# A change to a kernel

A Trainium2 kernel in raw Bass. Each change is traced through the code before it is run; then its result is given, and at the end why.

## The inputs

From the reference program:

~~~python
D_MODEL = 1024
BATCH = 1
SEQ = 512
DEPTH = 2
DEC_BATCH = 8
DEC_SEQ = 8
PAST_LEN = 1024
PAGE_SIZE = 128
N_A_LAYERS = DEPTH // 2
N_B_LAYERS = DEPTH - N_A_LAYERS
D_RNN = D_MODEL
N_LRU_BLOCKS = 8
LRU_BLOCK = D_RNN // N_LRU_BLOCKS
CONV_WIDTH = 4
LRU_C = 8.0
N_HEADS = 8
HEAD_DIM = D_MODEL // (2 * N_HEADS)
V_DIM = 2 * HEAD_DIM
D_FF = 2816
ROPE_THETA = 10000.0
Q_BLOCK = 128
NORM_EPS = 1e-6
N_ADA = 9
kernel_name = "yoco_hawk_diff_attn_macaron_adaln"
~~~

The reference program's inputs, by name, type and shape:

~~~text
x_prompt: float32 [1, 512, 1024]
x_sample: float32 [8, 8, 1024]
c_prompt: float32 [1, 1024]
c_sample: float32 [8, 1024]
state_conv: float32 [1, 8, 3, 1024]
state_h: float32 [1, 8, 1024]
cache_k: float32 [80, 128, 8, 2, 64]
cache_v: float32 [80, 128, 8, 128]
page_table: int32 [8, 8]
ada_w: float32 [2, 1024, 9216]
ada_b: float32 [2, 9216]
norm_g: float32 [2, 3, 1024]
ffn_w_gu: float32 [2, 2, 1024, 5632]
ffn_w_d: float32 [2, 2, 2816, 1024]
a_w_in: float32 [1, 1024, 2048]
a_conv_w: float32 [1, 4, 1024]
a_conv_b: float32 [1, 1024]
a_w_rg: float32 [1, 8, 128, 128]
a_b_rg: float32 [1, 1024]
a_w_ig: float32 [1, 8, 128, 128]
a_b_ig: float32 [1, 1024]
a_lambda: float32 [1, 1024]
a_w_out: float32 [1, 1024, 1024]
kv_ada_w: float32 [1024, 2048]
kv_ada_b: float32 [2048]
kv_norm_g: float32 [1024]
w_kv: float32 [1024, 2048]
b_w_q: float32 [1, 1024, 1024]
b_lambda: float32 [1, 4, 64]
b_subln_g: float32 [1, 128]
b_w_o: float32 [1, 1024, 1024]
final_g: float32 [1024]
~~~

## The kernel

This version passes the check below. Parts that the changes do not touch are left out, as marked.

~~~python
from contextlib import ExitStack
import math
import numpy as np
import concourse.bass as bass
from concourse import mybir
F32 = mybir.dt.float32
F32R = mybir.dt.float32r
I32 = mybir.dt.int32
ALU = mybir.AluOpType
ACT = mybir.ActivationFunctionType
AXX = mybir.AxisListType.X
P = 128
D_MODEL = 1024
SEQ = 512
DEC_BATCH = 8
DEC_SEQ = 8
PAST_LEN = 1024
PAGE = 128
N_HEADS = 8
# ... lines 20 to 29 left out
S_TOK = DEC_BATCH * DEC_SEQ
T = SEQ + S_TOK
TH = T // 2
PB = SEQ - TH
NC_ = 1 + DEC_BATCH
N_PAGES = PAST_LEN // PAGE
# ... lines 36 to 39 left out
TCH = TC // 2
S0 = SEQ + PADS
UNIT = 8 * 256
CHUNKS = (8, 8, 6)
STRIP_ORDER = (0, 2, 4, 6, 1, 3, 5, 7)
GROUP = 4
# ... lines 46 to 72 left out
CREDITS = {"k_out0": 16, "k_out1": 16, "v_out0": 16, "v_out1": 16, "w_done": 2, "w_lo": 2, "s0_free": 2,
           "s1_free": 2,
           "res_tmp": 1, "h_lo": 2,
           "rg_conv": NCV, "rg_scan": 2 * NSC, "rg_gate": NGA, "gates_done": 2, "rope_done": 2, "v_turned": 1,
           "v_ready": 2, "p_ready": 1, "att_ready": 2, "tp_done": 1, "attT_ready": 1, "pv_done": 8, "o_evac": 1,
           "nmx_ready": 1, "kg_done": 2, "ss_full": 1, "sp_ready": 1, "c_ready": 1, "at_done": 1,
           "at_ready": 1, "pvs_done": 1, "os_picked": 1, "os_evac": 1}
def trunk(nc, consts, xT, page_table, ada_w, w_gu, w_d8, w_d6, w_in, w_gate, w_out, w_kv, w_q, w_o, k_cache, v_cache,
# ... lines 81 to 83 left out
    def stage(kind, units=0, **more):
# ... lines 85 to 98 left out
        first = 0
# ... lines 100 to 135 left out
    with ExitStack() as ctx:
# ... lines 137 to 140 left out
        raw = [sb(f"raw{j}", [P, UNIT]) for j in range(2)]
        w_hi = [sb("w_hi0", [P, 8, 256], F32R)]
        w_lo = [sb("w_lo0", [P, 8, 256], F32R)]
# ... lines 144 to 164 left out
        eps_o = small[:, 243:244]
# ... lines 166 to 184 left out
        def laid(key, below, *tensors):
            with ExitStack() as part:
                if below is not None:
                    sb("below_" + key, [P, 2 * UNIT + below], F32, part)
                for name, shape, dt in tensors:
                    region[name] = sb(name, shape, dt, part)
# ... lines 191 to 194 left out
        hh = KT * T
# ... lines 196 to 199 left out
        laid("rglru", 4 * hh, *[(n, [P, TPAD if n == "xp" else TC], F32) for n in
                                ("xp", "xc0", "xc1", "th_r", "th_i", "tau", "a", "a2", "hs", "gv", "gt", "gy0",
                                 "gy1")])
        laid("rope_out", 2 * hh, ("rk0", [P, T], F32), ("rk1", [P, T], F32), ("vraw0", [P, T], F32), ("vraw1", [P, T], F32),
             ("vt0", [P, SEQ], F32), ("vt1", [P, SEQ], F32), ("vts0", [S_TOK, P], F32), ("vts1", [S_TOK, P], F32),
             ("swapped", [P, T], F32), ("rope_a", [P, T], F32), ("rope_b", [P, T], F32))
        laid("q_out", 4 * hh, ("oT", [P, N_HEADS, T], F32), ("qbd", [P, N_HEADS * 144], F32),
             ("ks", [P, N_HEADS, S_TOK], F32), ("q_swapped", [P, T], F32), ("q_a", [P, T], F32), ("q_b", [P, T], F32))
# ... lines 208 to 216 stand in the diff
        ada, ada_pro = R["ada"], R["ada_pro"]
# ... lines 218 to 220 left out
        swapped, rope_a, rope_b = R["swapped"], R["rope_a"], R["rope_b"]
# ... lines 222 to 227 stand in the diff
        pp, att, attT = [R["pp0"], R["pp1"]], nt[0][:, 0:SEQ], nt[1][:, 0:SEQ]
        o_sq, o_rs = sg[1][:, 0:SEQ], hf[1][:, 0:SEQ]
        samples = oT[:, :, SEQ:T]
        sq_s, rs_s = [pp[0][:, m, :].rearrange("p (h s) -> p h s", h=N_HEADS) for m in range(2)]
        qbd, probs, cmat, aT = R["qbd"], R["probs"], s_tmp, rstd
        new_sc, o_rows = hf[0][:, 0:S_TOK], sg[0][:, 0:256]
        ps = ctx.enter_context(nc.psum_tensor("ps", [P, 8, 512], F32))
# ... lines 235 to 244 left out
        def seq_cols(tile, first, n, seg=SEG):
            base = tile[:, first:first + (DEC_BATCH - 1) * seg + n]
            return bass.AP(base.tensor, base.offset, [list(base.ap[0]), [seg, DEC_BATCH], [1, n]])
        ident, ones = c("ident"), c("ones")
        sems = {}
# ... lines 250 to 253 left out
        for name in ("cst_in", "x_in", "pt_in", "cond_ready", "setup_done", "setup_exp", "setup_step", "raw_full0",
# ... lines 255 to 260 left out
                     "coef_ready", "att_part", "s_small", "k_full0", "k_full1", *[f"v_full{i}" for i in range(N_PAGES)],
                     "qbd_zero", "qbd_ready", "smasked", "smax", "snmx", "srs", "so_sq", "so_ln", "so_sum",
# ... lines 263 to 269 stand in the diff
            return n + CREDITS.get(name, 0)
# ... lines 271 to 275 left out
        def _(sp):
            credit(sp, "k_out0", "k_out1", "v_out0", "v_out1")
            sp.dma_start(cst[:, 0:LATE], consts[:, 0:LATE]).then_inc(sems["cst_in"], 16)
            sp.dma_start(x[:, :, :], xT).then_inc(sems["x_in"], 16)
            def group_load(g):
                if g == 8:
                    sp.wait_ge(sems["rg_scan"], NSC * KT + CREDITS["rg_scan"])
                if g == 19:
                    sp.wait_ge(sems["ss_lo"], 1)
                    sp.wait_ge(sems["h_lo"], h_out_o + CREDITS["h_lo"])
                if g >= 2:
                    sp.wait_ge(sems["ada_done"], 1 if g == 2 else g)
# ... lines 288 to 291 left out
            def unit_load(src, row, u, j):
                sp.wait_ge(sems["w_lo"], u - 1 + CREDITS["w_lo"])
                sp.dma_start(raw[j][:, 0:src.shape[-1]], src[row]).then_inc(sems[f"raw_full{j}"], 16)
                if u == 1:
                    sp.dma_start(cst[:, LATE:N_CONST], consts[:, LATE:N_CONST]).then_inc(sems["cst_late"], 16)
                    sp.dma_start(pt_sb[:, :], page_table).then_inc(sems["pt_in"], 16)
# ... lines 298 to 301 left out
            def page_of(b, p, cache):
                return sp.value_load(pt_sb[0:1, bass.ds(b * N_PAGES + p, 1)], min_val=0,
                                     max_val=cache.shape[0] - 1)
            def k_load(b, g):
                pages = [page_of(b, 4 * g + p, k_cache) for p in range(4)]
                sp.wait_ge(sems["kg_done"], 2 * (b - 1) + g + 1 + CREDITS["kg_done"])
                for p in range(4):
                    sp.dma_start(kr[g][:, p, :, :], k_cache[bass.ds(pages[p], 1)].rearrange(
# ... lines 310 to 318 stand in the diff
                if h >= 2:
                    sp.wait_ge(sems["pv_done"], 4 * (h - 1) + CREDITS["pv_done"])
                sp.dma_start(kh[j][:, :], kT_out[h, :, 0:SEQ]).then_inc(sems[f"kh_full{j}"], 16)
                sp.dma_start(vh[j][:, :, :], v_prompt[h]).then_inc(sems[f"vh_full{j}"], 16)
            for s in plan:
                u0 = s["u"]
                if s["units"]:
                    for i in range(s.get("loaded", 0) // 2, s["units"] // 2):
                        for j in range(2):
                            unit_load(s["src"], s["row"] + 2 * i + j, u0 + 2 * i + j, j)
                            if s["kind"] == "q" and (i, j) == (1, 0):
                                sp.wait_ge(sems["pt_in"], 16)
                                sp.wait_ge(sems["ada_done"], N_MOD_TILES // 8 - 1)
                                sp.wait_ge(sems["w_done"], u0 + CREDITS["w_done"])
                                for g in range(2):
                                    k_load(0, g)
                                for r in range(2):
                                    sp.wait_ge(sems[f"k_out{r}"], 16 * 4 + CREDITS[f"k_out{r}"])
                                    sp.wait_ge(sems[f"v_out{r}"], 16 * 8 + CREDITS[f"v_out{r}"])
                                sp.dma_start(ks[:, :, :], kT_out[:, :, SEQ:T].rearrange("h p s -> p h s"))\
                                    .then_inc(sems["s_small"], 16)
                                sp.dma_start(vs[:, :, :], v_sample.rearrange("h s e -> s h e"))\
                                    .then_inc(sems["s_small"], 16)
# ... lines 342 to 357 stand in the diff
                                k_load(n + 2, g)
                        if n == 2:
# ... lines 360 to 366 stand in the diff
                if s["kind"] == "kv":
                    sp.wait_ge(sems["rg_conv"], NCV * KT + CREDITS["rg_conv"])
                    sp.wait_ge(sems["rg_scan"], NSC * KT + CREDITS["rg_scan"])
                    sp.dma_start(conv_out, conv_sb[:, :, :, :]).then_inc(sems["state_out"], 16)
                    sp.dma_start(h_out, h_sb[:, :, :]).then_inc(sems["state_out"], 16)
                if s["kind"] == "final":
                    for n in range(2):
                        for k in (0, 4):
                            sp.wait_ge(sems["y_ready"], 8 * n + k + 4)
                            sp.dma_start(yT[k:k + 4, :, TH * n:TH * n + TH].rearrange("k p t -> p k t"),
                                         y[:, k:k + 4, TH * n:TH * n + TH]).then_inc(sems["out_y"], 16)
                    sp.wait_ge(sems["state_out"], 32)
                    sp.wait_ge(sems["out_y"], 64)
        @block.tensor
        def _(pe):
            credit(pe, "os_picked", "w_done", "gates_done", "v_turned", "tp_done", "pv_done", "kg_done",
                   "ss_full", "at_done", "pvs_done")
            def ada_burst(g):
# ... lines 385 to 388 left out
                for k in range(KT):
                    for t in range(GROUP):
                        mm = pe.matmul(ps[32 * t:32 * t + 32, 4 + g % 2, 0:256], act_c[:, k, :], tile[:, t, k, :],
                                       start=(k == 0), stop=(k == KT - 1))
                mm.then_inc(sems["ada_done"], 1)
            def ada_turn(g):
                pe.wait_ge(sems["ada_rows"], g + 1)
                for t in range(2):
                    at = 256 + GROUP * NC_ * t
# ... lines 398 to 407 stand in the diff
                        for r in (rhs_hi, rhs_lo):
                            pe.matmul(ps[:, 2 * s + n, 0:TH], whi, r[:, k, TH * n:TH * n + TH],
                                      start=(k == 0 and r is rhs_hi), stop=False)
                    for n in range(2):
                        mm = pe.matmul(ps[:, 2 * s + n, 0:TH], wlo, rhs_hi[:, k, TH * n:TH * n + TH],
                                       start=False, stop=(k == k_tiles - 1))
                mm.then_inc(sems[done], 1)
            def part(j, t, n, k, rhs_hi, rhs_lo, k_tiles, bank=None):
# ... lines 416 to 421 left out
            def first_unit(u, j, norm, sums):
                pe.wait_ge(sems["w_lo"], u + 1 + CREDITS["w_lo"])
# ... lines 424 to 427 left out
                for n in range(2):
                    if n == 1:
                        pe.wait_ge(sems["norm_s"], norm + 1)
                    for k in range(KT):
                        pe.wait_ge(sems["norm_lo"], 16 * norm + 8 * n + k + 1)
                        end = n == 1 and k == KT - 1
                        for t in range(2):
                            mm = part(j, t, n, k, hh_hi, hh_lo, KT)
                            if end:
                                mm.then_inc(sems["w_done" if t else "out0_full"], 1)
# ... lines 438 to 441 left out
                pe.wait_ge(sems["w_lo"], u + 1 + CREDITS["w_lo"])
# ... lines 443 to 449 left out
                            pe.wait_ge(sems["w_lo"], u + 2 + CREDITS["w_lo"])
# ... lines 451 to 465 left out
                                    mm.then_inc(sems["w_done" if t else "out0_full"], 1)
# ... lines 467 to 474 left out
            def unit_with_sums(u, j, kt, st):
                pe.wait_ge(sems["w_lo"], u + 1 + CREDITS["w_lo"])
# ... lines 477 to 479 left out
                for n in range(2):
                    for k in range(kt):
                        mm = part(j, 1, n, k, h_hi, h_lo, kt)
                        if n == 1 and k == kt - 2:
                            acc_sums(st)
                    mm.then_inc(sems["w_done" if n else "half_full"], 1)
                last_sums(st, 0)
            def unit_by_k(u, j, first):
                pe.wait_ge(sems["w_lo"], u + 1 + CREDITS["w_lo"])
                pe.wait_ge(sems["s0_free"], u + CREDITS["s0_free"])
                pe.wait_ge(sems["s1_free"], u + CREDITS["s1_free"])
                for k in range(KT):
                    pe.wait_ge(sems["h_lo"], first + k + 1 + CREDITS["h_lo"])
                    for t in range(2):
                        for n in range(2):
                            mm = part(j, t, n, k, h_hi, h_lo, KT)
                        if k == KT - 1:
                            mm.then_inc(sems["w_done" if t else "out0_full"], 1)
            def products_by_half(j, first):
                for n in range(2):
                    if n == 1:
                        pe.wait_ge(sems["ss_lo"], 1)
                    for k in range(KT):
                        if n == 0:
                            pe.wait_ge(sems["h_lo"], first + k + 1 + CREDITS["h_lo"])
                        whi, wlo = w_hi[j][:, k, 0:P], w_lo[j][:, k, 0:P]
                        for w, r in ((whi, h_hi), (whi, h_lo), (wlo, h_hi)):
# ... lines 507 to 513 stand in the diff
                    products_by_half(j, first)
                else:
                    tile_products(j, 0, rhs_hi, rhs_lo, 0, k_tiles, ready if j == 0 else None, first, "out0_full")
                if u in BURSTS:
                    ada_burst(BURSTS[u])
# ... lines 519 to 525 stand in the diff
                pe.wait_ge(sems["sq_sum"], 8 * st + 8)
                for n in range(2):
                    pe.matmul(ps[:, 6 + n, 0:TH], ones, rstd[:, TH * n:TH * n + TH], start=True, stop=False)
            def last_sums(st, n):
                pe.wait_ge(sems["sq_last"], 2 * st + n + 1)
                pe.matmul(ps[:, 6 + n, 0:TH], ones, sg[1][:, TH * n:TH * n + TH], start=False, stop=True)\
                    .then_inc(sems["sums_full"], 1)
            def turn_v(u, m):
                pe.wait_ge(sems["s1_free"], u + 1 + CREDITS["s1_free"])
                pe.wait_ge(sems["v_ready"], m + CREDITS["v_ready"])
                raw_v = vraw[m % 2]
                for b in range(4):
                    pe.transpose(ps[:, 6, P * b:P * b + P], raw_v[:, P * b:P * b + P], ident)
                pe.transpose(ps[0:S_TOK, 7, 0:P], raw_v[:, SEQ:T], ident).then_inc(sems["v_turned"], 1)
# ... lines 540 to 547 left out
            for s in plan:
                u0, norm = s["u"], s["norm"] - 1
                sums = s["stat"] - 1
                if s["kind"] == "rglru":
# ... lines 552 to 563 left out
                    for i in range(0, KT // 2 - 1):
                        for j in range(2):
                            unit(u0 + 2 * i + j + 1, 1 - j, hh_hi, hh_lo, KT, None, 0,
                                 between=lambda: gates(2 * i + j, j, i))
                    unit(u0 + KT - 1, 1, hh_hi, hh_lo, KT, None, 0, between=lambda: gates(KT - 2, 0, KT // 2 - 1))
                    gates(KT - 1, 1, KT // 2 - 1)
                if s["kind"] in ("up", "kv", "q"):
                    after_kv = s["kind"] == "up" and s["rope"] == N_HEADS and s["row"] == 0
                    for m in range(s["units"]):
                        u, j = u0 + m, m % 2
                        if u in pairs:
                            first_pair(u, norm, 0 if after_kv else sums,
                                       between=(lambda: turn_v(u0 - 1, KT - 1)) if after_kv else None)
                        elif u - 1 in pairs:
                            continue
                        elif s["kind"] == "kv" and m == KT - 1:
                            pe.wait_ge(sems["w_lo"], u + 1 + CREDITS["w_lo"])
                            pe.wait_ge(sems["s0_free"], u + CREDITS["s0_free"])
                            pe.wait_ge(sems["s1_free"], u + CREDITS["s1_free"])
                            for k in range(KT):
                                for t in range(2):
                                    for n in range(2):
                                        mm = part(j, t, n, k, hh_hi, hh_lo, KT)
                                    if k == KT - 1 and t == 0:
                                        mm.then_inc(sems["out0_full"], 1)
                                mm.then_inc(sems["w_done" if k == KT - 1 else "hh_free"], 1)
                                if k == 1:
# ... lines 591 to 597 stand in the diff
                        kt = s["k"]
                        if s["sums"] and m == s["units"] - 1:
# ... lines 600 to 602 left out
                        else:
                            unit(u0 + m, m % 2, h_hi, h_lo, kt, "h_lo", h_all - kt, by_half=("loaded" in s and m == 0))
                    if s["last"]:
                        last_sums(s["stat"], 1)
                if s["kind"] == "attention":
                    def scores(i, j, t):
                        n = P * (i + 1)
                        pe.wait_ge(sems["p_ready"], t + CREDITS["p_ready"])
                        for m in range(2):
                            rows = slice(64 * m, 64 * m + 64)
                            mm = pe.matmul(ps[:, 4 + m, 0:n], oT[rows, t // 4, P * i:P * i + P], kh[j][rows, 0:n],
# ... lines 614 to 621 stand in the diff
                            mm = pe.transpose(ps[:, 6, P * b:P * b + P], att[:, P * b:P * b + P], ident)
                        mm.then_inc(sems["tp_done"], 1)
                    def weigh(h, i, j, t):
                        pe.wait_ge(sems["attT_ready"], t + 1 + CREDITS["attT_ready"])
# ... lines 626 to 633 stand in the diff
                        mm.then_inc(sems["pv_done"], 1)
                    def page_scores(b, g):
# ... lines 636 to 641 stand in the diff
                                           qbd[:, P * h + strip.start:P * h + strip.stop], kr[g][:, :, h, :],
                                           start=(h % 2 == 0), stop=(h % 2 == 1))
                        mm.then_inc(sems["kg_done"], 1)
                    def new_scores(b, t):
                        pe.wait_ge(sems["attT_ready"], t + CREDITS["attT_ready"])
                        for h in STRIP_ORDER:
                            strip = slice(32 * (h // 2), 32 * (h // 2) + 32)
                            mm = pe.matmul(ps[strip, 6, 0:S_TOK], qbd[:, P * h + strip.start:P * h + strip.stop],
                                           ks[:, h, :], start=(h % 2 == 0), stop=(h % 2 == 1))
                        mm.then_inc(sems["ss_full"], 1)
                    def sample_turn(b):
                        pe.wait_ge(sems["c_ready"], b + 1 + CREDITS["c_ready"])
                        pe.wait_ge(sems["os_evac"], b + CREDITS["os_evac"])
                        for p in range(N_PAGES):
                            pe.matmul(ps[:, 3, S_TOK * p:S_TOK * p + S_TOK], probs[:, PAGE * p:PAGE * p + PAGE],
                                      cmat, start=True, stop=True)
                        pe.matmul(ps[0:S_TOK, 2, 0:S_TOK], probs[:, PAST_LEN:PAST_LEN + S_TOK], cmat,
                                  start=True, stop=True).then_inc(sems["at_done"], 1)
                    def page_outputs(b, g):
                        if g == 0:
                            pe.wait_ge(sems["at_ready"], b + 1 + CREDITS["at_ready"])
                        for p in range(4 * g, 4 * g + 4):
                            pe.wait_ge(sems[f"v_full{p}"], 16 * b + 16)
# ... lines 665 to 671 stand in the diff
                                at = PAST_LEN // 2 + 16 * q
                                mm = pe.matmul(ps[32 * q:32 * q + 16, 2, 0:256], aT[0:S_TOK, at:at + 16],
                                               vs[:, 2 * q:2 * q + 2, :].rearrange("s h e -> s (h e)"),
                                               start=False, stop=True)
                            mm.then_inc(sems["pvs_done"], 1)
                    def pick(b):
                        pe.wait_ge(sems["os_rows"], b + 1)
                        picks = ident.rearrange("p (q c) -> p q c", c=32)
                        for t in range(2):
                            mm = pe.matmul(ps[:, 3, 0:S_TOK].rearrange("p (q h s) -> p q h s", q=4, h=2)[:, :, t, :],
                                           o_rows[:, P * t:P * t + P], picks[:, :, 8 * t:8 * t + 8],
                                           start=True, stop=True)
                        mm.then_inc(sems["os_picked"], 1)
                    def scores_ahead(t):
                        n, i = t // 4, t % 4
                        if i == 0:
                            pe.wait_ge(sems[f"kh_full{n % 2}"], 16 * (n // 2) + 16)
                        scores(i, n % 2, t)
# ... lines 690 to 715 stand in the diff
                    pe.wait_ge(sems["s_small"], 32)
                    for g in range(2):
                        page_scores(0, g)
                    new_scores(0, 0)
# ... lines 720 to 725 stand in the diff
                        .then_inc(sems["ss_sum"], 1)
        @block.scalar
        def _(act):
            credit(act, "rg_gate", "p_ready", "attT_ready", "sp_ready", "at_ready")
            def split_unit(u, j):
                act.wait_ge(sems[f"raw_full{j}"], 16 * (u[0] + 1))
                act.wait_ge(sems["w_done"], u[1] - 1 + CREDITS["w_done"])
                act.activation(w_hi[j][:, :, :].rearrange("p k n -> p (k n)"), raw[j][:, :], ACT.Copy)\
                   .then_inc(sems["w_hi"], 1)
            def split_half(u, j, half):
                if half == 0:
                    act.wait_ge(sems[f"raw_full{j}"], 16 * (u // 2 + 1))
                    act.wait_ge(sems["w_done"], u - 1 + CREDITS["w_done"])
                part = slice(4 * half, 4 * half + 4)
                cols = slice(4 * 256 * half, 4 * 256 * half + 4 * 256)
                done = act.activation(w_hi[j][:, part, :].rearrange("p k n -> p (k n)"), raw[j][:, cols], ACT.Copy)
                if half == 1:
                    done.then_inc(sems["w_hi"], 1)
# ... lines 744 to 782 left out
                        act.wait_ge(sems["w_done"], s["u"] + CREDITS["w_done"])
# ... lines 784 to 809 left out
                        act.wait_ge(sems["w_done" if t else "out0_full"], count("w_done" if t else "out0_full", u + m + 1))
# ... lines 811 to 818 left out
                        act.wait_ge(sems["w_done"], u + m + 1 + CREDITS["w_done"])
# ... lines 820 to 846 left out
            for at, s in enumerate(plan):
# ... lines 848 to 927 left out
                        act.wait_ge(sems["w_done"], u + 1 + CREDITS["w_done"])
# ... lines 929 to 1011 left out
                                act.wait_ge(sems["w_done"], u + 1 + CREDITS["w_done"])
# ... lines 1013 to 1020 left out
                if s["kind"] == "attention":
                    def exps(i, t):
# ... lines 1023 to 1025 left out
                        for m in range(2):
                            e = act.activation(pp[i % 2][:, m, 0:n], ps[:, 4 + m, 0:n], ACT.Exp,
                                               bias=nmx[:, m:m + 1], accum_out=sums[i % 2][:, m:m + 1])
                        e.then_inc(sems["p_ready"], 1)
                    def turned(i, t):
                        n = P * (i + 1)
                        act.wait_ge(sems["tp_done"], t + 1 + CREDITS["tp_done"])
                        act.wait_ge(sems["pv_done"], t + CREDITS["pv_done"])
                        act.activation(attT[:, 0:n], ps[:, 6, 0:n], ACT.Copy).then_inc(sems["attT_ready"], 1)
                    def sample_exp(b):
                        act.wait_ge(sems["snmx"], b + 1)
                        act.wait_ge(sems["at_done"], b + CREDITS["at_done"])
                        act.activation(probs[:, 0:PAST_LEN], page_sc, ACT.Exp, bias=nmxs, accum_out=sumss2[:, 0:1])
                        act.activation(probs[:, PAST_LEN:PAST_LEN + S_TOK], new_sc, ACT.Exp, bias=nmxs,
                                       accum_out=sumss2[:, 1:2]).then_inc(sems["sp_ready"], 1)
# ... lines 1041 to 1045 left out
                           .then_inc(sems["at_ready"], 1)
                    def sample_rows(b):
# ... lines 1048 to 1060 stand in the diff
                    def head_hi(h):
                        act.wait_ge(sems["kg_done"], 2 * DEC_BATCH + CREDITS["kg_done"])
                        act.wait_ge(sems["so_n"], h + 1)
                        act.activation(h_hi[:, h, 0:SEQ], oT[:, h, 0:SEQ], ACT.Copy).then_inc(sems["h_hi"], 1)
# ... lines 1065 to 1080 stand in the diff
                                    head_hi(h)
                    act.preload_act_table_set("natural_log_exp_and_others")
# ... lines 1083 to 1088 stand in the diff
                       .then_inc(sems["ss_ln"], 1)
                    act.wait_ge(sems["ss_ln"], 1)
                    act.activation(rs_s, rs_s, ACT.Exp, scale=-0.5).then_inc(sems["ss_rs"], 1)
                    head_hi(N_HEADS - 1)
# ... lines 1093 to 1095 left out
        def _(dve):
# ... lines 1097 to 1171 left out
                dve.wait_ge(sems["w_done"], u - 1 + CREDITS["w_done"])
                dve.tensor_tensor(w_lo[j][:, :, :].rearrange("p k n -> p (k n)"), raw[j][:, :],
                                  w_hi[j][:, :, :].rearrange("p k n -> p (k n)").bitcast(F32),
                                  ALU.subtract).then_inc(sems["w_lo"], 1)
# ... lines 1176 to 1226 left out
                    dve.wait_ge(sems["w_done"], u + m + 1 + CREDITS["w_done"])
# ... lines 1228 to 1311 left out
                    dve.wait_ge(sems["w_done"], u + 1 + CREDITS["w_done"])
                else:
                    dve.wait_ge(sems["w_done" if t else "out0_full"], count("w_done" if t else "out0_full", u + 1))
# ... lines 1315 to 1326 left out
                dve.wait_ge(sems["w_done" if t else "out0_full"], count("w_done" if t else "out0_full", u + 1))
# ... lines 1328 to 1341 left out
            for at, s in enumerate(plan):
# ... lines 1343 to 1369 left out
                            dve.wait_ge(sems["w_done"], u + 1 + CREDITS["w_done"])
# ... lines 1371 to 1528 left out
                if s["kind"] == "attention":
                    causal = c("causal").unsqueeze(1).to_broadcast([P, 2, P])
                    def maximum(i, t):
                        n = P * (i + 1)
                        dve.wait_ge(sems["sc_full"], t + 1)
                        dve.tensor_tensor(ps[:, 4:6, P * i:P * i + P], ps[:, 4:6, P * i:P * i + P], causal,
                                          ALU.add).then_inc(sems["masked"], 1)
                        dve.wait_ge(sems["masked"], t + 1)
                        dve.wait_ge(sems["nmx_ready"], t + CREDITS["nmx_ready"])
                        dve.wait_ge(sems["p_ready"], t + CREDITS["p_ready"])
                        dve.tensor_reduce(nmx, ps[:, 4:6, 0:n], AXX, ALU.max, negate=True)\
                           .then_inc(sems["nmx_ready"], 1)
# ... lines 1541 to 1555 left out
                    def head_out(h):
                        dve.wait_ge(sems["pv_done"], 4 * h + 4 + CREDITS["pv_done"])
                        dve.tensor_copy(oT[:, h, 0:SEQ], ps[:, 7, :]).then_inc(sems["o_evac"], 1)
                    def sample_mask(b):
                        dve.wait_ge(sems["ss_full"], b + 1 + CREDITS["ss_full"])
                        dve.wait_ge(sems["sp_ready"], b + CREDITS["sp_ready"])
                        dve.tensor_tensor(new_sc, ps[:, 6, 0:S_TOK], c("smask")[:, bass.ds(S_TOK * b, S_TOK)], ALU.add)\
                           .then_inc(sems["smasked"], 1)
                    def sample_max(b):
                        dve.wait_ge(sems["smasked"], b + 1)
                        dve.tensor_reduce(mxs2[:, 0:1], page_sc, AXX, ALU.max).then_inc(sems["smax"], 1)
                        dve.tensor_reduce(mxs2[:, 1:2], new_sc, AXX, ALU.max).then_inc(sems["smax"], 1)
                        dve.wait_ge(sems["smax"], 3 * b + 2)
                        dve.tensor_tensor(mxs, mxs2[:, 0:1], mxs2[:, 1:2], ALU.max).then_inc(sems["smax"], 1)
                        dve.wait_ge(sems["smax"], 3 * b + 3)
                        dve.tensor_scalar(nmxs, mxs, -1.0, None, ALU.mult).then_inc(sems["snmx"], 1)
                    def sample_coef(b):
                        dve.wait_ge(sems["sp_ready"], b + 1 + CREDITS["sp_ready"])
                        dve.tensor_tensor(sumss, sumss2[:, 0:1], sumss2[:, 1:2], ALU.add).then_inc(sems["srs"], 1)
                        dve.wait_ge(sems["srs"], 3 * b + 1)
                        dve.reciprocal(rss, sumss).then_inc(sems["srs"], 1)
                        dve.wait_ge(sems["srs"], 3 * b + 2)
                        dve.tensor_tensor(coef, rss, row_sign, ALU.mult).then_inc(sems["srs"], 1)
                        dve.wait_ge(sems["srs"], 3 * b + 3)
                        dve.wait_ge(sems["at_done"], b + CREDITS["at_done"])
                        dve.tensor_scalar(cmat, c("comb"), coef, None, ALU.mult).then_inc(sems["c_ready"], 1)
                    def sample_out(b):
                        dve.wait_ge(sems["os_picked"], b + 1 + CREDITS["os_picked"])
                        dve.tensor_copy(oT[:, :, bass.ds(SEQ + DEC_SEQ * b, DEC_SEQ)],
                                        ps[:, 3, 0:S_TOK].rearrange("p (h s) -> p h s", h=N_HEADS))\
                           .then_inc(sems["os_evac"], 1)
                    def head_norm(h):
                        dve.wait_ge(sems["so_rs"], h + 1)
                        dve.wait_ge(sems["o_evac"], h + 1 + CREDITS["o_evac"])
                        dve.scalar_tensor_tensor(oT[:, h, 0:SEQ], oT[:, h, 0:SEQ], gain_o, o_rs, ALU.mult,
# ... lines 1591 to 1619 stand in the diff
                    dve.wait_ge(sems["ss_rs"], 1)
# ... lines 1621 to 1626 left out
        def _(pool):
# ... lines 1628 to 1642 left out
            for s in plan:
# ... lines 1644 to 1648 left out
                if s["kind"] in ("up", "rglru"):
                    for i in range(1 if s["u"] in pairs else 0, s["units"] // 2):
# ... lines 1651 to 1655 left out
                if s["kind"] == "attention":
                    pool.wait_ge(sems["qbd_zero"], 1)
# ... lines 1658 to 1663 stand in the diff
                            pool.tensor_copy(out, oT[64 * m:64 * m + 64, :, bass.ds(SEQ + DEC_SEQ * b, DEC_SEQ)])\
                                .then_inc(sems["qbd_ready"], 1)
                    for h in range(N_HEADS):
                        if h >= 6:
                            pool.wait_ge(sems["pvs_done"], DEC_BATCH + CREDITS["pvs_done"])
# ... lines 1669 to 1760 left out
~~~

## The check

Each version is built for the chip and then run in the instruction-level simulator with its race detector on. The run must end, and the outputs must be finite and agree with the reference within bounds. A version can fail by a data race, a semaphore race, a deadlock, NaN or inf, wrong values, a read of memory that it has not written, or a refusal by the build. The simulator fills memory that was never written with NaN and refuses most reads of bytes that still belong to an earlier tile.

## Change 1, to the kernel above

~~~diff
--- before.py
+++ after.py
@@ -208,9 +208,9 @@
         laid("pages", 2 * hh, ("kr0", [P, 4, N_HEADS, PAGE], F32), ("kr1", [P, 4, N_HEADS, PAGE], F32),
              ("vs", [S_TOK, N_HEADS, P], F32))
         laid("outputs", 0, ("y", [P, KT, T], F32))
-        laid("heads", 0, *[(f"vr{i}", [P, N_HEADS * P], F32) for i in range(4)],
-             ("kh0", [P, SEQ], F32), ("kh1", [P, SEQ], F32), ("vh0", [P, 4, P], F32), ("vh1", [P, 4, P], F32),
-             ("pp0", [P, 2, SEQ], F32), ("pp1", [P, 2, SEQ], F32))
+        for j in range(2):
+            laid(f"heads{j}", j * hh, *[(f"vr{i}", [P, N_HEADS * P], F32) for i in (j, j + 2)],
+                 (f"kh{j}", [P, SEQ], F32), (f"vh{j}", [P, 4, P], F32), (f"pp{j}", [P, 2, SEQ], F32))
         laid("weights", 4 * hh + N_HEADS * (T + 144 + S_TOK), ("probs", [P, PAST_LEN + S_TOK], F32))
         R = region
         hh_hi, hh_lo, h_hi, h_lo = R["hh_hi"], R["hh_lo"], R["h_hi"], R["h_lo"]
@@ -222,6 +222,7 @@
         rk, vraw, vt, vts = [R["rk0"], R["rk1"]], [R["vraw0"], R["vraw1"]], [R["vt0"], R["vt1"]], [R["vts0"], R["vts1"]]
         kr, y = [R["kr0"], R["kr1"]], R["y"]
         vr = [R[f"vr{i}"] for i in range(N_PAGES)]
+        first_vr = vr[0:4] + [raw[i // 2][:, 1024 * (i % 2):1024 * (i % 2) + 1024] for i in range(4)]
         oT, ks, vs = R["oT"], R["ks"], R["vs"]
         kh, vh = [R["kh0"], R["kh1"]], [R["vh0"], R["vh1"]]
         q_swapped, q_a, q_b = R["q_swapped"], R["q_a"], R["q_b"]
@@ -263,7 +264,7 @@
                      "so_rs", "so_n", "ss_sq", "ss_sum", "ss_ln", "ss_rs", "ss_n", "ss_hi", "ss_lo", "v_used",
                      "pair_full", "pair_gate", "pair_prod", "pair_hi", "pair_swap", "pair_bank", "pair_t2",
                      "pair_rope", "pair_v",
-                     "state_out",
+                     "state_out", "hq_free",
                      "rg_pad", *CREDITS):
             sem(name)
         def count(name, n):
@@ -310,9 +311,10 @@
                         "o p (h n) -> p (o h) n", h=N_HEADS)).then_inc(sems[f"k_full{g}"], 16)
             def v_load(b, p):
                 page = page_of(b, p, v_cache)
-                if b:
+                if b and not (b == 1 and p >= 4):
                     sp.wait_ge(sems["v_used"], N_PAGES * (b - 1) + p + 1)
-                sp.dma_start(vr[p][:, :], v_cache[bass.ds(page, 1)].rearrange("o p n -> p (o n)"))\
+                to = (vr if b else first_vr)[p]
+                sp.dma_start(to[:, :], v_cache[bass.ds(page, 1)].rearrange("o p n -> p (o n)"))\
                     .then_inc(sems[f"v_full{p}"], 16)
             def head_load(h):
                 j = h % 2
@@ -342,16 +344,22 @@
                             if s["kind"] == "rglru":
                                 sp.wait_ge(sems["gates_done"], 2 * i + j - 1 + CREDITS["gates_done"])
                                 sp.dma_start(gw[j], w_gate[2 * i + j]).then_inc(sems[f"gw_full{j}"], 16)
+                if s["kind"] == "q":
+                    for p in range(4, N_PAGES):
+                        sp.wait_ge(sems["w_lo"], u0 + 3 + (p - 4) // 2 + CREDITS["w_lo"])
+                        v_load(0, p)
+                    for p in range(4):
+                        sp.wait_ge(sems["hq_free"], 2 + 2 * (p // 2))
+                        v_load(0, p)
+                    sp.wait_ge(sems["hq_free"], 6)
+                    for h in range(2):
+                        head_load(h)
                 if s["kind"] == "attention":
                     sp.wait_ge(sems["w_done"], u0 + CREDITS["w_done"])
-                    for h in range(2):
-                        head_load(h)
-                    for p in range(4):
-                        v_load(0, p)
+                    for p in range(4, N_PAGES):
+                        v_load(1, p)
                     for g in range(2):
                         k_load(1, g)
-                    for p in range(4, N_PAGES):
-                        v_load(0, p)
                     for n in range(DEC_BATCH):
                         if n + 2 < DEC_BATCH:
                             for g in range(2):
@@ -360,7 +368,7 @@
                             for j in range(2):
                                 unit_load(w_o, j, u0 + j, j)
                         if n + 1 < DEC_BATCH:
-                            for p in range(N_PAGES):
+                            for p in range(N_PAGES if n else 4):
                                 v_load(n + 1, p)
                         if n + 2 < N_HEADS:
                             head_load(n + 2)
@@ -398,10 +406,12 @@
                     mm = pe.matmul(ps[:, 4 + g % 2, at:at + GROUP * NC_], ada_row[g % 2][:, P * t:P * t + P],
                                    c("fold"), start=True, stop=True)
                 mm.then_inc(sems["ada_turned"], 1)
-            def tile_products(j, half_tile, rhs_hi, rhs_lo, s, k_tiles, ready, first, done):
+            def tile_products(j, half_tile, rhs_hi, rhs_lo, s, k_tiles, ready, first, done, freed=None):
                 for k in range(k_tiles):
                     if ready:
                         pe.wait_ge(sems[ready], first + k + 1 + CREDITS[ready])
+                    if k and freed:
+                        mm.then_inc(sems[freed], 1)
                     whi = w_hi[j][:, k, P * half_tile:P * half_tile + P]
                     wlo = w_lo[j][:, k, P * half_tile:P * half_tile + P]
                     for n in range(2):
@@ -507,7 +517,7 @@
                             mm = pe.matmul(ps[:, n, 0:TH], w, r[:, k, TH * n:TH * n + TH],
                                            start=(k == 0 and w is whi and r is h_hi), stop=(k == KT - 1 and w is wlo))
                 mm.then_inc(sems["out0_full"], 1)
-            def unit(u, j, rhs_hi, rhs_lo, k_tiles, ready, first, between=None, by_half=False):
+            def unit(u, j, rhs_hi, rhs_lo, k_tiles, ready, first, between=None, by_half=False, freed=None):
                 pe.wait_ge(sems["w_lo"], u + 1 + CREDITS["w_lo"])
                 pe.wait_ge(sems["s0_free"], u + CREDITS["s0_free"])
                 if by_half:
@@ -519,7 +529,7 @@
                 if between:
                     between()
                 pe.wait_ge(sems["s1_free"], u + CREDITS["s1_free"])
-                tile_products(j, 1, rhs_hi, rhs_lo, 1, k_tiles, None, 0, "w_done")
+                tile_products(j, 1, rhs_hi, rhs_lo, 1, k_tiles, None, 0, "w_done", freed)
                 if u in BURSTS:
                     ada_turn(BURSTS[u])
             def acc_sums(st):
@@ -591,7 +601,8 @@
                                     turn_v(u - 1, m - 1)
                         else:
                             unit(u, j, hh_hi, hh_lo, KT, None, 0,
-                                 between=(lambda: turn_v(u - 1, m - 1)) if s["kind"] == "kv" else None)
+                                 between=(lambda: turn_v(u - 1, m - 1)) if s["kind"] == "kv" else None,
+                                 freed="hq_free" if s["kind"] == "q" and m == s["units"] - 1 else None)
                 if s["kind"] == "down":
                     h_all = s["h"]
                     for m in range(s["units"]):
@@ -614,8 +625,8 @@
                                            start=True, stop=True)
                         mm.then_inc(sems["sc_full"], 1)
                     def turn(n, i, t, more):
-                        if i == 0 or (i == 1 and more):
-                            pe.wait_ge(sems["smasked"], n + 1 + i)
+                        if i == 0 or (i == 2 and more):
+                            pe.wait_ge(sems["smasked"], n + 1 + i // 2)
                         pe.wait_ge(sems["att_ready"], t + 1 + CREDITS["att_ready"])
                         pe.wait_ge(sems["attT_ready"], t + CREDITS["attT_ready"])
                         for b in range(i + 1):
@@ -626,8 +637,6 @@
                         if i == 0:
                             pe.wait_ge(sems[f"vh_full{j}"], 16 * (h // 2) + 16)
                             pe.wait_ge(sems["o_evac"], h + CREDITS["o_evac"])
-                            if h:
-                                pe.wait_ge(sems["so_ln"], h)
                         for b in range(i + 1):
                             mm = pe.matmul(ps[:, 7, P * i:P * i + P], vh[j][:, b, :], attT[:, P * b:P * b + P],
                                            start=(b == 0), stop=(b == i))
@@ -636,6 +645,8 @@
                         pe.wait_ge(sems["qbd_ready"], 2 * b + 2)
                         pe.wait_ge(sems["sp_ready"], b + CREDITS["sp_ready"])
                         pe.wait_ge(sems[f"k_full{g}"], 64 * b + 64)
+                        if g == 1 and b >= 2:
+                            pe.wait_ge(sems["so_ln"], b - 1)
                         for h in STRIP_ORDER:
                             strip = slice(32 * (h // 2), 32 * (h // 2) + 32)
                             mm = pe.matmul(ps[strip, g, :].rearrange("p (n k) -> p n k", k=PAGE),
@@ -665,7 +676,8 @@
                             for q in range(4):
                                 mm = pe.matmul(ps[32 * q:32 * q + 16, 2, 0:256],
                                                aT[:, S_TOK * p + 16 * q:S_TOK * p + 16 * q + 16],
-                                               vr[p][:, 256 * q:256 * q + 256], start=(p == 0), stop=False)
+                                               (vr if b else first_vr)[p][:, 256 * q:256 * q + 256],
+                                               start=(p == 0), stop=False)
                             mm.then_inc(sems["v_used"], 1)
                         if g == 1:
                             for q in range(4):
@@ -690,26 +702,29 @@
                     def head_sums(h):
                         pe.wait_ge(sems["o_evac"], h + 1 + CREDITS["o_evac"])
                         pe.wait_ge(sems["so_sq"], h + 1)
-                        pe.matmul(ps[:, 7, :], ones, o_sq, start=True, stop=True).then_inc(sems["so_sum"], 1)
+                        pe.wait_ge(sems["sp_ready"], min(h + 2, DEC_BATCH) + CREDITS["sp_ready"])
+                        pe.matmul(ps[:, 1, :], ones, o_sq, start=True, stop=True).then_inc(sems["so_sum"], 1)
                     def round_(n, j, more):
                         for i in range(4):
                             t = 4 * n + i
+                            if t + 1 < 4 * N_HEADS:
+                                scores_ahead(t + 1)
+                            turn(n, i, t, more)
                             if i == 0 and more:
                                 page_scores(n + 1, 0)
                             if i == 0 and n:
-                                head_sums(n - 1)
+                                pick(n - 1)
                             if i == 1:
+                                if n:
+                                    head_sums(n - 1)
+                                if more:
+                                    new_scores(n + 1, t + 1)
+                                sample_turn(n)
                                 if more:
                                     page_scores(n + 1, 1)
-                                    new_scores(n + 1, t)
-                                sample_turn(n)
                             if i >= 2:
                                 page_outputs(n, i - 2)
-                            if t + 1 < 4 * N_HEADS:
-                                scores_ahead(t + 1)
-                            turn(n, i, t, more)
                             weigh(n, i, j, t)
-                        pick(n)
                     pe.wait_ge(sems["w_done"], u0 + CREDITS["w_done"])
                     pe.wait_ge(sems["ada_evac"], N_MOD_TILES // 8 - 1)
                     pe.wait_ge(sems["rope_done"], 2 * N_HEADS + CREDITS["rope_done"])
@@ -720,6 +735,7 @@
                     scores_ahead(0)
                     for n in range(N_HEADS):
                         round_(n, n % 2, n < N_HEADS - 1)
+                    pick(N_HEADS - 1)
                     head_sums(N_HEADS - 1)
                     pe.wait_ge(sems["ss_sq"], 1)
                     pe.matmul(ps[:, 4, :], ones, sq_s.rearrange("p h s -> p (h s)"), start=True, stop=True)\
@@ -1048,13 +1064,14 @@
                         act.wait_ge(sems["pvs_done"], b + 1 + CREDITS["pvs_done"])
                         act.wait_ge(sems["os_picked"], b + CREDITS["os_picked"])
                         act.activation(o_rows, ps[:, 2, 0:256], ACT.Copy).then_inc(sems["os_rows"], 1)
-                    def head_gain(h):
+                    def head_square(h):
                         act.wait_ge(sems["o_evac"], h + 1 + CREDITS["o_evac"])
                         act.wait_ge(sems["so_sum"], h)
                         act.activation(o_sq, oT[:, h, 0:SEQ], ACT.Square).then_inc(sems["so_sq"], 1)
+                    def head_gain(h):
                         act.wait_ge(sems["so_sum"], h + 1)
                         act.wait_ge(sems["so_n"], h)
-                        act.activation(o_rs, ps[:, 7, :], ACT.Ln, scale=1.0 / P, bias=eps_o)\
+                        act.activation(o_rs, ps[:, 1, :], ACT.Ln, scale=1.0 / P, bias=eps_o)\
                            .then_inc(sems["so_ln"], 1)
                         act.wait_ge(sems["so_ln"], h + 1)
                         act.activation(o_rs, o_rs, ACT.Exp, scale=-0.5).then_inc(sems["so_rs"], 1)
@@ -1065,16 +1082,17 @@
                     def round_(n, more):
                         for i in range(4):
                             exps(i, 4 * n + i)
+                            if i == 3 and more:
+                                sample_exp(n + 1)
+                            turned(i, 4 * n + i)
                             if i == 0 and n:
-                                head_gain(n - 1)
-                            if i == 3:
-                                if more:
-                                    sample_exp(n + 1)
-                                sample_rows(n)
+                                sample_rows(n - 1)
+                                head_square(n - 1)
                             if i == 1:
+                                if n:
+                                    head_gain(n - 1)
                                 sample_turned(n)
-                            turned(i, 4 * n + i)
-                            if i == 0 and n == 3:
+                            if i == 2 and n == 3:
                                 split_unit((u0 // 2, u0), 0)
                             if not more:
                                 for h in ((), (0, 1, 2), (3, 4), (5, 6))[i]:
@@ -1083,6 +1101,8 @@
                     sample_exp(0)
                     for n in range(N_HEADS):
                         round_(n, n < N_HEADS - 1)
+                    sample_rows(DEC_BATCH - 1)
+                    head_square(N_HEADS - 1)
                     head_gain(N_HEADS - 1)
                     act.wait_ge(sems["ss_sum"], 1)
                     act.activation(rs_s.rearrange("p h s -> p (h s)"), ps[:, 4, :], ACT.Ln, scale=1.0 / P, bias=eps_o)\
@@ -1591,29 +1611,32 @@
                                                  ALU.mult).then_inc(sems["so_n"], 1)
                     def round_(n, more):
                         for i in range(4):
-                            if i == 1 and more:
+                            if i == 2 and more:
                                 sample_mask(n + 1)
                             differ(i, 4 * n + i)
-                            if i == 1:
-                                if more:
-                                    sample_max(n + 1)
-                                if n:
-                                    head_norm(n - 1)
+                            if i == 0 and n:
+                                head_out(n - 1)
                             if i < 3:
                                 maximum(i + 1, 4 * n + i + 1)
+                            if i == 0 and n:
+                                sample_out(n - 1)
+                            if i == 2 and more:
+                                sample_max(n + 1)
+                        if more:
+                            maximum(0, 4 * n + 4)
+                            sample_coef(n + 1)
+                        if n:
+                            head_norm(n - 1)
                         if n == 3:
                             split_unit(u0, 0)
-                        if more:
-                            sample_coef(n + 1)
-                            maximum(0, 4 * n + 4)
-                        head_out(n)
-                        sample_out(n)
                     sample_mask(0)
                     sample_max(0)
                     sample_coef(0)
                     maximum(0, 0)
                     for n in range(N_HEADS):
                         round_(n, n < N_HEADS - 1)
+                    head_out(N_HEADS - 1)
+                    sample_out(DEC_BATCH - 1)
                     dve.wait_ge(sems["os_evac"], DEC_BATCH + CREDITS["os_evac"])
                     dve.tensor_tensor(sq_s, samples, samples, ALU.mult).then_inc(sems["ss_sq"], 1)
                     head_norm(N_HEADS - 1)
@@ -1658,6 +1681,7 @@
                     pool.wait_ge(sems["rope_done"], 2 * N_HEADS + CREDITS["rope_done"])
                     for b in range(0, DEC_BATCH):
                         pool.wait_ge(sems["ss_full"], b + CREDITS["ss_full"])
+                        pool.wait_ge(sems["kg_done"], 2 * b + CREDITS["kg_done"])
                         for m in range(2):
                             base = qbd[64 * m:64 * m + 64, 8 * m:8 * m + 8]
                             out = bass.AP(base.tensor, base.offset, [list(base.ap[0]), [144, N_HEADS], [1, DEC_SEQ]])
~~~

### Trace

1. Hunks in order.
 - `laid("heads")` splits into heads0 and heads1 at `j * hh`, each holding vr j, vr j+2, kh j, vh j, pp j.
 - `first_vr` is vr0..3 plus four 1024-column quarters of raw0 and raw1.
 - New semaphore `hq_free`.
 - `v_load` skips its `v_used` wait for b == 1, p >= 4, and uses `first_vr` for b = 0.
 - SP: batch-0 value pages and heads 0, 1 load at the end of the q stage. Attention starts with `v_load(1, p)` for p 4..7, and trip n = 0 loads only p 0..3.
 - `tile_products`/`unit` gain `freed`, used on the last q unit.
 - PE: `turn` waits `smasked` at i = 2; `weigh` loses its `so_ln` wait; `page_scores` gains one; head sums move from bank 7 to bank 1; the round is reordered and `pick` comes one round later.
 - ACT and DVE rounds are reordered; `head_gain` is split.
 - Pool gains a `kg_done` wait.

2. Space. hh = 8 * 576 = 4608 floats. One heads region is 2048 + 512 + 512 + 1024 = 4096, below 4608, so heads0 stays inside the first hh block and heads1 inside the second. From the old 0..2hh footprint and the new frees, these blocks are taken to be hh_hi and hh_lo; the laying line is left out.

3. Are the early loads into those blocks safe? `mm.then_inc(sems[freed], 1)` at trip k marks the last matmul of tile k-1, so the count runs 1..7. Half 0 has already been issued, and the Trainium skill's TensorE page says matmuls complete in program order. Value 2 frees floats 0..1151; vr0 and vr1 need 1024. Value 4 frees 2304; vr2 and vr3 end at 2048. Value 6 frees 3456; kh and vh end at 3072. The pp area at 3072..4095 is written by `exps`, which follows scores issued after `w_done`. All covered.

4. Do the raw quarters collide with the q weights? For q, 1024 columns in units of 256 give 4 units. `unit_load` for u waits `u - 1 + CREDITS`, meaning u-1 splits, so raw[u%2] frees once unit u-2 is split. Pages 4, 5 (raw0) wait u0+3, which is after unit u0+2. Pages 6, 7 (raw1) wait u0+4, after unit u0+3. Later `unit_load(w_o, ...)` at n = 2 follows `v_load(2, p)` of trip 1, which waited `v_used` up to 16. Batch 0 is long consumed by then.

5. Is the dropped `v_used` wait harmless for data? Batch 0 pages 4..7 sit in raw and batch 1's go to vr[4..7], so the bytes differ. Where vr4..7 lie is left out; the old load to them followed a `kg_done` wait, the new one only `w_done`. No conclusion is drawn on that placement.

6. Is it harmless for the semaphore? Both loads end in `.then_inc(sems[f"v_full{p}"], 16)`. Take p = 4. `v_load(0, 4)` is issued once w_lo reaches its value for u0+3. SP then waits on `w_lo`, `hq_free` and `w_done`, all raised by DVE or PE work on the q units, and none of these depends on page 4's arrival. Then `v_load(1, 4)` goes out. No `v_full4` wait precedes it on SP, and its first consumer is PE in round 0: `pe.wait_ge(sems[f"v_full{p}"], 16 * b + 16)`, value 16 for b = 0.
 So two DMAs on v_full4 are in flight with nothing ordering one's completion before the other's issue. The DMA page of the Trainium skill warns of two DMAs in flight on one semaphore: sixteen engines finish independently, and a shared semaphore's wait can pass before the earlier transfer has landed. Same queue is no cure, as that page says completion is not FIFO per issuing engine. The same holds for p = 5, 6, 7.

7. Do other semaphores keep one transfer per wait? For p < 4, b = 1 waits `v_used` p + 1, which PE raises after its `v_full` wait. Batch 2 onward waits `v_used` 8 * (b - 1) + p + 1. `k_load(1, g)` waits `kg_done` of batch 0. `head_load(2)` waits `pv_done`. Only v_full4..7 lost the chain.

8. PE round, n = 0, 3, 7. At i = 1 `new_scores(n+1, t+1)` waits attT_ready past `turned(1)`, so bank 6 is free. `turn` at i = 2 waits `smasked` n+2, raised by `sample_mask(n+1)` placed before `differ(2)`. `page_scores(n+1, 0)` at i = 0 needs qbd of n+1; Pool waits ss_full and kg_done for batches 0..n, all issued in earlier rounds. No cycle here.

9. Bank 1. `head_sums(n-1)` waits sp_ready n+1, so `sample_exp(n)` has read the page scores. `page_scores(n+1, 1)` waits so_ln n, raised by `head_gain(n-1)`, which ACT reaches after `turned(1)`, already fed by PE's `turn`. At the end, `head_sums(7)` clamps to 8 and waits so_sq 8, after ACT finished `head_gain(6)`. Bank 7 now needs only `o_evac`, which `weigh` keeps.

10. Banks 2 and 3. `pick(n-1)` waits os_rows n, which ACT raises after `turned(0)`. `sample_turn(n)` waits os_evac n from `sample_out(n-1)` at DVE i = 0. In round 7 `head_hi(6)` waits so_n 7, raised by DVE's `head_norm(6)` after `differ(3)`; that needs so_rs 7 from ACT's i = 1, earlier in ACT's queue. It drains.

11. Weighing. The round reordering holds up in the printed lines, as do the early frees. The fault likely met first is v_full4..7: two unordered 16-increments that the wait for 16 may mix, likely present on every run since no `v_full` wait separates the two issues. The placement of vr4..7 is a lesser unknown. The forecast is a semaphore race report at PE's batch-0 page wait.

Verdict before the run: it fails with a semaphore race (chance of passing: 9 in 100).

### Result

The version passed the check. It also gave the right result on a Trainium2 chip.

## Why change 1 passed

A near version failed with a data race:

~~~text
RaceCondition: Single-core race (core 0)
WRITE(qbd) without proper synchronization with prior op READ(qbd) which is PE instruction #12606, but this WRITE is only synchronized with PE instructions through #12596.
Prior Instruction I-15812 :  PE Matmult wait:S[s_k_full1]>=128 out=[dt.float32@ps_set+512:[[4096, 32], [1, 512]]] in=[dt.float32@kr1_set:[[4096, 128], [1024, 4], [1, 128]], dt.float32@qbd_set:[[1152, 128], [1, 32]]] start_tensor_calc=True stop_tensor_calc=False tile_size=(128, 32) tile_position=(0, 0) 
[cut]
~~~

From that version to this one:

~~~diff
--- before.py
+++ after.py
@@ -1682,4 +1682,5 @@
                     for b in range(0, DEC_BATCH):
                         pool.wait_ge(sems["ss_full"], b + CREDITS["ss_full"])
+                        pool.wait_ge(sems["kg_done"], 2 * b + CREDITS["kg_done"])
                         for m in range(2):
                             base = qbd[64 * m:64 * m + 64, 8 * m:8 * m + 8]
~~~

The tightest place is Pool's rewrite of `qbd`. Before the change PE issued `page_scores(n + 1, 1)` and then `new_scores(n + 1, t)`, so `ss_full` also covered the group-1 reads of `qbd`. The new round issues `new_scores(n + 1, t + 1)`, `sample_turn(n)` and only then `page_scores(n + 1, 1)`. `ss_full` now rises with group 1 still to come, and Pool could overwrite `qbd` for the next batch.

The added `pool.wait_ge(sems["kg_done"], 2 * b + CREDITS["kg_done"])` closes this: at b = 2 it asks for both groups of batches 0 and 1. It forms no cycle, since those groups are issued in earlier rounds.

The near version lacks only this line. Its message names the read: `S[s_k_full1]>=128` is `64 * b + 64` at b = 1, group 1. PE #12606 lies ten past #12596; likely #12596 ends `new_scores`, nine matmuls of `sample_turn` follow, and #12606 is the first strip. The rule, from code and message, is that another engine's write must be ordered after the last read, here by a wait on a semaphore raised by the last reader.

The printed lines do not order the two loads on `v_full4` to `v_full7`. The checker reported nothing there and the chip result was right; why it reported nothing is not shown.

The trace in hindsight. The forecast was wrong. Step 6 saw that `if b and not (b == 1 and p >= 4):` lets a second 16-increment go out before any `v_full` wait, and the Trainium skill's DMA page warns of that. Step 11 then forecast that the checker would report it and called it present "on every run". Mixing needs the batch-0 load still to be in flight, yet four more pages, two head loads and the waits on `hq_free` and `w_done` come between.

Step 8 did visit the new Pool wait, but asked only about a cycle. It never asked why the wait was needed. The diff of `round_` in PE shows it: `page_scores(n + 1, 1)` moved below `new_scores`, so `ss_full` stopped meaning that `qbd` was fully read. The passing kernel before the change was protected by that old order.

To carry over. When a reordering moves a buffer's last read past the instruction that raises its release semaphore, check that the next writer now waits on the new last reader. Where two loads on one semaphore lack an ordering wait, treat it as a risk and not as a certain report.
